# A change to a kernel

A Trainium2 kernel in Tile for eight cores. Each change is traced through the code before it is run; then its result is given, and at the end why.

## The inputs

From the reference program:

~~~python
D_MODEL = 1024
BATCH = 1
SEQ = 512
DEPTH = 1
CHUNK = 64
MEM_LEN = 256
MIX_DIM = D_MODEL
GLA_HEADS = 4
GLA_DV = MIX_DIM // 2 // GLA_HEADS
GLA_DK = GLA_DV // 2
GLA_GATE_RANK = 16
GLA_TAU = 16.0
SB_HEADS = 8
SB_HD = MIX_DIM // 2 // SB_HEADS
SB_BLOCK = 128
MEM_HEADS = 4
MEM_HD = D_MODEL // MEM_HEADS
N_EXPERTS = 32
TOP_K = 4
D_EXPERT = D_MODEL
SWIGLU_LIMIT = 7.0
SWIGLU_ALPHA = 1.702
EXPERT_BLOCK = 128
EPS = 1e-5
Q_G = GLA_HEADS * GLA_DK
V_G = GLA_HEADS * GLA_DV
SB_W = SB_HEADS * SB_HD
IN_SPLITS = (Q_G, Q_G, V_G, GLA_GATE_RANK, V_G, SB_W, SB_W, SB_W)
IN_DIM = sum(IN_SPLITS)
IN_OFFSETS = tuple(int(v) for v in np.cumsum(IN_SPLITS)[:-1])
kernel_name = "hybrid_gla_stickbreak_moe_block"
_drawn_inputs = setup_float32
def setup_float32(seed: int = 0) -> dict:
    key = jax.random.key(0)
    ks = jax.random.split(key, 24)
    def nrm(k, shape, scale):
        return jax.random.normal(k, shape, jnp.float32) * scale
    def gain(k, shape):
        return 1.0 + 0.05 * jax.random.normal(k, shape, jnp.float32)
    L = DEPTH
    return {
        'x': nrm(ks[0], (BATCH, SEQ, D_MODEL), 1.0),
        'mem': nrm(ks[1], (BATCH, MEM_LEN, D_MODEL), 1.0),
        'g_mix': gain(ks[2], (L, D_MODEL)),
        'w_in': nrm(ks[3], (L, D_MODEL, IN_DIM), D_MODEL ** -0.5),
        'w_gla_gate': nrm(ks[4], (L, GLA_GATE_RANK, Q_G), GLA_GATE_RANK ** -0.5),
        'b_gla_gate': nrm(ks[5], (L, Q_G), 0.5),
        'g_gla_head': gain(ks[6], (L, GLA_DV)),
        'w_out': nrm(ks[7], (L, MIX_DIM, D_MODEL), MIX_DIM ** -0.5),
        'g_mem_q': gain(ks[8], (L, D_MODEL)),
        'g_mem_kv': gain(ks[9], (L, D_MODEL)),
        'w_mq': nrm(ks[10], (L, D_MODEL, MEM_HEADS * MEM_HD), D_MODEL ** -0.5),
        'w_mk': nrm(ks[11], (L, D_MODEL, MEM_HEADS * MEM_HD), D_MODEL ** -0.5),
        'w_mv': nrm(ks[12], (L, D_MODEL, MEM_HEADS * MEM_HD), D_MODEL ** -0.5),
        'w_mo': nrm(ks[13], (L, MEM_HEADS * MEM_HD, D_MODEL), (MEM_HEADS * MEM_HD) ** -0.5),
        'g_ffn': gain(ks[14], (L, D_MODEL)),
        'w_router': nrm(ks[15], (L, D_MODEL, N_EXPERTS), D_MODEL ** -0.5),
        'b_router': nrm(ks[16], (L, N_EXPERTS), 0.01),
        'w_gu': nrm(ks[17], (L, N_EXPERTS, D_MODEL, 2 * D_EXPERT), D_MODEL ** -0.5),
        'b_gu': nrm(ks[18], (L, N_EXPERTS, 2 * D_EXPERT), 0.02),
        'w_down': nrm(ks[19], (L, N_EXPERTS, D_EXPERT, D_MODEL), D_EXPERT ** -0.5),
        'b_down': nrm(ks[20], (L, N_EXPERTS, D_MODEL), 0.02),
        'g_final': gain(ks[21], (D_MODEL,)),
    }
def setup_float32(seed=0):
    import zlib
    import numpy as np
    out = dict(_drawn_inputs(seed))
    spreads = {}
    factors = {'b_gu': 5.846, 'b_down': 6.682}
    for name, (base, spread) in spreads.items():
        noise = np.random.default_rng([zlib.crc32(name.encode()), seed]).standard_normal(out[name].shape)
        drawn = base * np.exp(spread * noise) if base else spread * noise
        out[name] = __import__('jax').numpy.asarray(drawn.astype(out[name].dtype))
    for name, factor in factors.items():
        out[name] = (out[name] * factor).astype(out[name].dtype)
    return out
def setup_inputs():
    return {k: jnp.asarray(v).astype(jnp.bfloat16) for k, v in setup_float32(0).items()}
~~~

## The kernel

This version passes the check below.

~~~python
import concourse.bass as bass
import concourse.tile as tile
from concourse import mybir
ACT = mybir.ActivationFunctionType
OP = mybir.AluOpType
AX = mybir.AxisListType
BF = mybir.dt.bfloat16
F32 = mybir.dt.float32
I32 = mybir.dt.int32
FR = mybir.dt.float32r
GROUPS = [list(range(8))]
CAP = 96
EPS = 1e-5
STAGE = None
def input_shard_spec():
    c = ("core_a", "core_b", "hbm")
    return {
        "w_in": (None, c, None),
        "w_mk": (None, None, c),
        "w_mv": (None, None, c),
        "w_gu": (None, c, None, None),
        "b_gu": (None, c, None),
        "w_down": (None, c, None, None),
    }
def kernel(tc, ins, outs):
    nc = tc.nc
    out = outs[0]
    V, S, G, T = nc.vector, nc.scalar, nc.gpsimd, nc.tensor
    last = [None]
    def mm(o, l, r, start=True, stop=True, skip=False):
        last[0] = T.matmul(o, l, r, start=start, stop=stop, skip_group_check=skip)
        return last[0]
    from contextlib import ExitStack
    st = ExitStack()
    st.enter_context(tc.manual_schedule(engines={mybir.EngineType.Activation}))
    const = st.enter_context(tc.tile_pool(name="const", bufs=1, side="left"))
    wexp = st.enter_context(tc.tile_pool(name="wexp", bufs=1, side="left"))
    psum = st.enter_context(tc.tile_pool(name="psum", bufs=7, space=bass.MemoryType.PSUM))
    psw = st.enter_context(tc.tile_pool(name="psw", bufs=1, space=bass.MemoryType.PSUM))
    pwarm = psw.tile([128, 512], F32, name="pwarm")
    wz = const.tile([128, 512], BF, name="wz")
    V.memset(wz[:], 0.0)
    def warm(n):
        with tc.issue_after(last[0].ins):
            for _ in range(n):
                mm(pwarm[:], wz[:, 0:128], wz[:], True, True)
    def ps(shape=None, dt=F32):
        t = psum.tile([128, 512] if dt == F32 else [128, 1024], dt, tag="b", name="b")
        return t
    ident = const.tile([128, 128], BF, name="ident")
    G.memset(ident[:], 0.0)
    G.affine_select(out=ident[:], in_=ident[:], pattern=[[-1, 128]], compare_op=OP.not_equal, fill=1.0, base=0, channel_multiplier=1)
    nones = const.tile([128, 128], BF, name="nones")
    V.memset(nones[:], -1.0)
    ones = const.tile([128, 128], BF, name="ones")
    V.memset(ones[:], 1.0)
    mhalf = const.tile([128, 1], F32, name="mhalf")
    V.memset(mhalf[:], -0.5)
    epst = const.tile([128, 1], F32, name="epst")
    V.memset(epst[:], EPS)
    gfin = const.tile([128, 512], BF, name="gfin")
    gall = const.tile([128, 4, 4], F32, name="gall")
    bgT = const.tile([128, 64], F32, name="bgT")
    bgl = const.tile([128, 64], F32, name="bgl")
    bdn = const.tile([32, 1024], BF, name="bdn")
    dense = ExitStack()
    dp = dense.enter_context(tc.tile_pool(name="dense", bufs=1, side="left"))
    mid = ExitStack()
    bp = mid.enter_context(tc.tile_pool(name="mid", bufs=1, side="right"))
    def dtile(shape, dt, name, tag=None):
        return dp.tile(shape, dt, name=name, tag=tag or name)
    def btile(shape, dt, name, tag=None):
        return bp.tile(shape, dt, name=name, tag=tag or name)
    X = ins["x"][0]
    oc = None
    bulk = []
    def load(o, i):
        d = nc.sync.dma_start(out=o, in_=i)
        if len(bulk) >= 2:
            tc.add_manual_dep(d.ins, bulk[-2].ins.name, mybir.DependencyInfo(mybir.DependencyClass.Sync, mybir.DependencyReason.DATA), reason="bulk")
        bulk.append(d)
        return d
    ident_f = dtile([128, 128], F32, "ident_f")
    V.tensor_copy(ident_f[:], ident[:])
    st1 = btile([128, 8192], BF, "st1", "wmq")
    st2 = btile([128, 8192], BF, "st2", "wout")
    w_raw = st1[:, 0:3088]
    x_sb = st1[:, 4096:8192].rearrange("p (c d) -> p c d", c=4)
    stA = st2[:, 0:2048].rearrange("p (s c) -> p s c", s=8)
    stB = st2[:, 2048:4608].rearrange("p (s c) -> p s c", s=8)
    g8 = dtile([8, 128], BF, "g8")
    wgate = dtile([16, 256], BF, "wgate")
    nc.sync.dma_start(out=w_raw[:, 1552:3088], in_=ins["w_in"][0][:, 1552:3088])
    S.dma_start(out=w_raw[:, 0:1552], in_=ins["w_in"][0][:, 0:1552])
    for c in range(4):
        nc.sync.dma_start(out=x_sb[:, c, :], in_=X[c * 128:(c + 1) * 128, :])
    S.dma_start(out=g8[:], in_=ins["g_mix"][0].rearrange("(k p) -> k p", p=128))
    S.dma_start(out=wgate[:], in_=ins["w_gla_gate"][0])
    S.preload_act_table_set("softplus")
    pid = nc.sync.partition_id()
    oc = pid * 64
    bgate = dtile([128, 64], BF, "bgate")
    nc.sync.dma_start(out=bgate[:], in_=ins["b_gla_gate"][0][bass.ds((pid // 2) * 64, 64)].partition_broadcast(128))
    ghead = dtile([64, 1], BF, "ghead")
    nc.sync.dma_start(out=ghead[:], in_=ins["g_gla_head"][0][bass.ds((pid % 2) * 64, 64)].unsqueeze(1))
    mem_sb = dtile([128, 2, 1024], BF, "mem_sb")
    gkv = dtile([128, 1024], BF, "gkv")
    load(mem_sb[:], ins["mem"][0].rearrange("(c p) d -> p c d", p=128))
    load(gkv[:], ins["g_mem_kv"][0].partition_broadcast(128))
    wmk = dtile([128, 8, 128], BF, "wmk")
    wmv = dtile([128, 8, 128], BF, "wmv")
    load(wmk[:], ins["w_mk"][0].rearrange("(p k) c -> p k c", k=8))
    load(wmv[:], ins["w_mv"][0].rearrange("(p k) c -> p k c", k=8))
    def load_rows(t_, src):
        for q in range(4):
            load(t_[:, 2 * q:2 * q + 2, :], src[q * 256:(q + 1) * 256, :].rearrange("(k p) n -> p k n", p=128))
    def load_expert(e, gu_t, dn_t):
        for q in range(8):
            load(gu_t[:, q, :], ins["w_gu"][0, e][q * 128:(q + 1) * 128, :])
        load_rows(dn_t, ins["w_down"][0, e])
    gu_w, dn_w = {}, {}
    gu_w[0] = wexp.tile([128, 8, 2048], BF, tag="gu", name="gu")
    dn_w[0] = wexp.tile([128, 8, 1024], BF, tag="dn", name="dn")
    for q in range(4):
        load(gu_w[0][:, q, :], ins["w_gu"][0, 0][q * 128:(q + 1) * 128, :])
    xres = btile([128, 512], BF, "xres")
    for h in range(2):
        nc.sync.dma_start(out=xres[h * 64:(h + 1) * 64, :], in_=X[bass.ds(oc, 64), h * 512:(h + 1) * 512])
    gmq = btile([128, 512], BF, "gmq")
    gff = btile([128, 512], BF, "gff")
    for t_, gs_ in ((gmq, ins["g_mem_q"][0]), (gff, ins["g_ffn"][0]), (gfin, ins["g_final"])):
        for h in range(2):
            nc.sync.dma_start(out=t_[h * 64:(h + 1) * 64, :], in_=gs_[h * 512:(h + 1) * 512].partition_broadcast(64))
    wr = btile([128, 8, 32], BF, "wr")
    nc.sync.dma_start(out=wr[:], in_=ins["w_router"][0].rearrange("(k p) e -> p k e", p=128))
    br = btile([1, 32], BF, "br")
    nc.sync.dma_start(out=br[:], in_=ins["b_router"][0:1, :])
    bgu_r = dtile([64, 128], BF, "bgu_r")
    nc.sync.dma_start(out=bgu_r[:], in_=ins["b_gu"][0].rearrange("e (f p) -> (e f) p", p=128))
    nc.sync.dma_start(out=bdn[:], in_=ins["b_down"][0])
    def evac_dump(ap, p0, rows, cols):
        nc.sync.dma_start(out=out[0, p0:p0 + rows, 0:cols], in_=ap)
    def close():
        dense.close()
        mid.close()
        st.close()
    for q in range(4, 8):
        load(gu_w[0][:, q, :], ins["w_gu"][0, 0][q * 128:(q + 1) * 128, :])
    pg = ps(dt=BF)
    T.transpose(pg[0:16, 0:128], w_raw[:, 1024:1040], ident[:])
    wglT = dtile([16, 128], BF, "wglT")
    V.tensor_copy(wglT[:], pg[0:16, 0:128])
    pw = ps()
    mm(pw[:, 0:256], wglT[:], wgate[:])
    V.tensor_copy(stA[:, :, 0:192].rearrange("p s (a c) -> p a s c", a=3), w_raw[:, 1552:3088].rearrange("p (a s c) -> p a s c", a=3, s=8))
    for d in range(2):
        V.tensor_copy(stA[:, d::2, 192:256], w_raw[:, 256:512].rearrange("p (s c) -> p s c", s=4))
    S.copy(out=stB[:, :, 0:64], in_=w_raw[:, 512:1024].rearrange("p (s c) -> p s c", s=8))
    vgx = w_raw[:, 512:1024].rearrange("p (s d c) -> p s d c", d=2, c=64)
    for d in range(2):
        V.tensor_copy(stB[:, d::2, 64:128], vgx[:, :, 1 - d, :])
        S.copy(out=stB[:, d::2, 256:320], in_=w_raw[:, 0:256].rearrange("p (s c) -> p s c", s=4))
        V.tensor_copy(stB[:, d::2, 128:192], pw[:, 0:256].rearrange("p (s c) -> p s c", s=4))
    S.copy(out=stB[:, :, 192:256], in_=w_raw[:, 1040:1552].rearrange("p (s c) -> p s c", s=8))
    wA = st2[:, 4608:6656].rearrange("p (k c) -> p k c", k=8)
    wBt = btile([128, 8, 320], BF, "wBt", "kvR")
    wB = wBt[:]
    with tc.collective(replica_groups=GROUPS, shared_outs=[wA, wB], sems=2) as cc:
        inc = cc.remote_dma_broadcast_einops(wA, stA, remote_sem=cc.sems[0], rearrange="R p S c -> S p R c")
        inc2 = cc.remote_dma_broadcast_einops(wB, stB, remote_sem=cc.sems[1], rearrange="R p S c -> S p R c")
        cc.wait_inc(cc.sems[0], inc, acquire=[wA])
        cc.wait_inc(cc.sems[1], inc2, acquire=[wB])
    trin = const.tile([128, 128], BF, name="trin")
    G.memset(trin[:], -1.0)
    G.affine_select(out=trin[:], in_=trin[:], pattern=[[-1, 128]], compare_op=OP.is_ge, fill=0.0, base=0, channel_multiplier=1)
    negm = const.tile([128, 128], BF, name="negm")
    G.memset(negm[:], 0.0)
    G.affine_select(out=negm[:], in_=negm[:], pattern=[[1, 128]], compare_op=OP.is_gt, fill=-1e30, base=0, channel_multiplier=-1)
    gt = const.tile([128, 128], BF, name="gt")
    G.memset(gt[:], -1.0 / 16)
    G.affine_select(out=gt[:], in_=gt[:], pattern=[[-1, 128]], compare_op=OP.is_gt, fill=0.0, base=0, channel_multiplier=1)
    G.memset(gt[64:128, 0:64], 0.0)
    ustr = const.tile([128, 128], BF, name="ustr")
    G.memset(ustr[:], 1.0)
    G.affine_select(out=ustr[:], in_=ustr[:], pattern=[[1, 128]], compare_op=OP.is_gt, fill=0.0, base=0, channel_multiplier=-1)
    ind = const.tile([128, 2], BF, name="ind")
    V.memset(ind[:], 0.0)
    V.memset(ind[0:64, 0:1], -1.0 / 16)
    V.memset(ind[64:128, 1:2], -1.0 / 16)
    kd2 = dtile([128, 4, 2, 64], BF, "kd2")
    G.memset(kd2[:], 0.0)
    fold = const.tile([128, 128], F32, name="fold")
    G.memset(fold[:], 0.0)
    for b in (0, 64, -64):
        G.affine_select(out=fold[:], in_=fold[:], pattern=[[-1, 128]], compare_op=OP.not_equal, fill=1.0, base=b, channel_multiplier=1)
    selb = const.tile([128, 16], F32, name="selb")
    V.tensor_reduce(out=selb[:], in_=ident[:].rearrange("q (r p) -> q p r", r=8), axis=AX.X, op=OP.add)
    sel = const.tile([128, 4, 64], BF, name="sel")
    V.memset(sel[:], 0.0)
    for j in range(4):
        V.tensor_copy(sel[:, j, j * 16:(j + 1) * 16], selb[:])
    ioti = const.tile([128, CAP], I32, name="ioti")
    G.iota(ioti[:], pattern=[[1, CAP]], base=0, channel_multiplier=0)
    iota = const.tile([128, CAP], BF, name="iota")
    V.tensor_copy(iota[:], ioti[:])
    trf = dtile([128, 2, 128], FR, "trf")
    V.tensor_copy(trf[:, 0, :], trin[:])
    V.tensor_copy(trf[:, 1, :], nones[:])
    pgm = ps(dt=BF)
    T.transpose(pgm[:, 0:8], g8[:], ident[0:8, 0:8])
    gm = dtile([128, 8], F32, "gm")
    V.tensor_copy(gm[:], pgm[:, 0:8])
    ss = dtile([128, 4], F32, "ssx")
    rx = dtile([128, 4], F32, "rx")
    prb = ps()
    xg = dtile([128, 8, 512], FR, "xg", "xg")
    for c in range(4):
        pt = ps(dt=BF)
        for k in range(8):
            T.transpose(pt[:, k * 128:(k + 1) * 128], x_sb[:, c, k * 128:(k + 1) * 128], ident[:])
        V.tensor_tensor(out=xg[:, :, c * 128:(c + 1) * 128], in0=pt[:].rearrange("p (k t) -> p k t", k=8), in1=gm[:].unsqueeze(2).to_broadcast([128, 8, 128]), op=OP.mult)
        junk = dp.tile([128, 1024], BF, tag="junk", name="junk", bufs=1)
        S.activation(out=junk[:], in_=x_sb[:, c, :], func=ACT.Square, accum_out=ss[:, c:c + 1])
    G.tensor_scalar(out=rx[:], in0=ss[:], scalar1=1.0 / 1024, scalar2=EPS, op0=OP.mult, op1=OP.add)
    G.tensor_tensor(out=rx[:], in0=rx[:], in1=mhalf[:].to_broadcast([128, 4]), op=OP.pow)
    gh2 = dtile([64, 1], F32, "gh2")
    V.tensor_scalar(out=gh2[:], in0=ghead[:], scalar1=1.0, scalar2=None, op0=OP.mult)
    mn = dtile([128, 2, 1024], BF, "mn")
    for c in range(2):
        junk = dp.tile([128, 1024], BF, tag="junk", name="junk", bufs=1)
        ss_ = dp.tile([128, 1], F32, tag="ss", name="ss_", bufs=2)
        S.activation(out=junk[:], in_=mem_sb[:, c, :], func=ACT.Square, accum_out=ss_[:])
        r = dp.tile([128, 1], F32, tag="r", name="r", bufs=2)
        G.tensor_scalar(out=r[:], in0=ss_[:], scalar1=1.0 / 1024, scalar2=EPS, op0=OP.mult, op1=OP.add)
        G.tensor_tensor(out=r[:], in0=r[:], in1=mhalf[:], op=OP.pow)
        G.tensor_scalar(out=mn[:, c, :], in0=mem_sb[:, c, :], scalar1=r[:], scalar2=None, op0=OP.mult)
        G.tensor_tensor(out=mn[:, c, :], in0=mn[:, c, :], in1=gkv[:], op=OP.mult)
    wQ = dtile([128, 8, 128], FR, "wQ")
    wC = dtile([128, 8, 320], FR, "wC")
    wD = dtile([128, 8, 128], FR, "wD")
    S.copy(out=wQ[:], in_=wA[:, :, 0:128])
    V.tensor_copy(wC[:, :, 0:128], wA[:, :, 128:256])
    V.tensor_copy(wC[:, 0:4, 128:320], wB[:, 0:4, 0:192])
    S.copy(out=wC[:, 4:8, 128:320], in_=wB[:, 4:8, 0:192])
    G.tensor_copy(out=wD[:], in_=wB[:, :, 192:320])
    wout = btile([128, 8, 1024], BF, "wout", "wout")
    wo = ins["w_out"][0]
    for q in range(2):
        for h in range(2):
            load(wout[h * 64:(h + 1) * 64, 4 * q:4 * q + 4, :], wo[h * 512 + q * 256:h * 512 + (q + 1) * 256, :].rearrange("(r p) n -> p r n", p=64))
    wmq = btile([128, 8, 1024], BF, "wmq", "wmq")
    load_rows(wmq, ins["w_mq"][0])
    load_rows(dn_w[0], ins["w_down"][0, 0])
    warm(8)
    pA = ps()
    for k in range(8):
        mm(pA[:], wQ[:, k, :], xg[:, k, :], k == 0, k == 7)
    for c in range(4):
        mm(prb[:, c * 128:(c + 1) * 128], rx[:, c:c + 1].to_broadcast([128, 128]), ident_f[:])
    rbc = dtile([128, 512], F32, "rbc")
    S.copy(out=rbc[:], in_=prb[:])
    qsT = dtile([64, 512], BF, "qsT")
    ksT = dtile([64, 512], BF, "ksT")
    V.scalar_tensor_tensor(out=qsT[:], in0=pA[0:64, :], scalar=0.125, in1=rbc[0:64, :], op0=OP.mult, op1=OP.mult)
    V.tensor_tensor(out=ksT[:], in0=pA[64:128, :], in1=rbc[64:128, :], op=OP.mult)
    vv = dtile([128, 4, 192], BF, "vv")
    kgf = dtile([128, 4, 64], F32, "kgf")
    glg = dtile([128, 4, 64], F32, "glg")
    def proj_c(c):
        pC = ps()
        for k in range(8):
            mm(pC[:, 0:320], xg[:, k, c * 128:(c + 1) * 128], wC[:, k, :], k == 0, k == 7)
        V.scalar_tensor_tensor(out=glg[:, c, :], in0=pC[:, 256:320], scalar=rx[:, c:c + 1], in1=bgate[:], op0=OP.mult, op1=OP.add)
        V.tensor_scalar(out=kgf[:, c, :], in0=pC[:, 64:128], scalar1=rx[:, c:c + 1], scalar2=None, op0=OP.mult)
        V.tensor_scalar(out=vv[:, c, 64:192], in0=pC[:, 128:256], scalar1=rx[:, c:c + 1], scalar2=None, op0=OP.mult)
        V.tensor_scalar(out=vv[:, c, 0:64], in0=pC[:, 0:64], scalar1=rx[:, c:c + 1], scalar2=None, op0=OP.mult)
    proj_c(0)
    zt = []
    sp = dtile([128, 4, 512], FR, "sp")
    for i in range(4):
        z = ps()
        zt.append(z)
        mm(z[:, i * 128:512], ksT[:, i * 128:(i + 1) * 128], qsT[:, i * 128:512], True, True)
        mm(z[:, i * 128:(i + 1) * 128], ident[:], negm[:], False, True, skip=True)
        S.activation(out=sp[:, i, i * 128:512], in_=z[:, i * 128:512], func=ACT.Softplus)
    for c in range(1, 4):
        proj_c(c)
    spg = dtile([128, 4, 64], BF, "spg")
    S.activation(out=spg[:], in_=glg[:], func=ACT.Softplus, scale=-1.0)
    pB = ps()
    for k in range(8):
        mm(pB[:], wD[:, k, :], xg[:, k, :], k == 0, k == 7)
    rgs = dtile([64, 512], F32, "rgs")
    V.tensor_tensor(out=rgs[:], in0=pB[0:64, :], in1=rbc[0:64, :], op=OP.mult)
    qgT = dtile([64, 512], BF, "qgT")
    V.scalar_tensor_tensor(out=qgT[:], in0=pB[64:128, :], scalar=0.125, in1=rbc[64:128, :], op0=OP.mult, op1=OP.mult)
    spr = dtile([64, 512], F32, "spr")
    S.activation(out=spr[:], in_=rgs[:], func=ACT.Softplus, scale=-1.0)
    S.preload_act_table_set("natural_log_exp_and_others")
    mT = dtile([128, 8, 256], BF, "mT", "mT")
    for c in range(2):
        pt = ps(dt=BF)
        for k in range(8):
            T.transpose(pt[:, k * 128:(k + 1) * 128], mn[:, c, k::8], ident[:])
        S.copy(out=mT[:, :, c * 128:(c + 1) * 128], in_=pt[:].rearrange("p (k t) -> p k t", k=8))
    pd = ps()
    mm(pd[:, 0:256], gt[:], spg[:].rearrange("p c d -> p (c d)"))
    for c in range(4):
        mm(pd[0:64, 256 + 2 * c:258 + 2 * c], spg[:, c, :], ind[:])
    fdec = dtile([128, 256], F32, "fdec")
    S.activation(out=fdec[:], in_=pd[:, 0:256], func=ACT.Exp)
    dec = dtile([64, 64, 8], F32, "dec", "junk")
    S.activation(out=dec[:], in_=pd[0:64, 256:264].unsqueeze(1).to_broadcast([64, 64, 8]), func=ACT.Exp)
    V.memset(dec[:, :, 0:1], 0.0)
    fv = fdec[:].rearrange("p (c d) -> p c d", c=4)
    for b in range(2):
        V.tensor_tensor(out=kd2[b * 64:(b + 1) * 64, :, b, :], in0=kgf[b * 64:(b + 1) * 64], in1=fv[b * 64:(b + 1) * 64], op=OP.mult)
    for i in range(3, -1, -1):
        for j in range(i, 4):
            mm(zt[i][:, j * 128:512], trf[:, 0 if j == i else 1, :], sp[:, j, j * 128:512], False, True, skip=True)
    AT = dtile([128, 4, 512], BF, "AT", "xg")
    for i in (3, 2, 1, 0):
        S.activation(out=AT[:, i, i * 128:512], in_=zt[i][:, i * 128:512], func=ACT.Exp)
    oh = dtile([128, 8, 2, 64], BF, "oh")
    pU = [ps(), ps()]
    stb = dtile([64, 128, 8], BF, "stb")
    for hf in range(2):
        for n in range(8):
            mm(pU[hf][0:64, n:512:8], kd2[:, n // 2, n % 2, :], vv[:, n // 2, 64 + hf * 64:128 + hf * 64])
        V.tensor_tensor_scan(out=stb[:, hf * 64:(hf + 1) * 64, :].rearrange("p v n -> p (v n)"), data0=dec[:].rearrange("p v n -> p (v n)"), data1=pU[hf][0:64, :], initial=0.0, op0=OP.mult, op1=OP.add)
    po = ps()
    for n_, i in enumerate((0, 3, 2, 1)):
        mm(po[64:128, i * 128:512], vv[:, i, 0:64], AT[:, i, i * 128:512], n_ == 0, True, skip=True)
    warm(6)
    pog = ps()
    for n in range(8):
        mm(pog[:, n * 64:(n + 1) * 64], stb[:, :, n], qgT[:, n * 64:(n + 1) * 64])
    sq = dtile([128, 512], BF, "sq")
    S.activation(out=sq[:], in_=pog[:], func=ACT.Square)
    pss = ps()
    mm(pss[0:64, :], ones[:, 0:64], sq[:])
    warm(14)
    V.tensor_tensor(out=rgs[:], in0=pog[0:64, :], in1=rgs[:], op=OP.mult)
    rg = dtile([64, 512], F32, "rg", "wD")
    S.activation(out=rg[:], in_=pss[0:64, :], func=ACT.Ln, scale=1.0 / 128, bias=epst[0:64, :])
    V.scalar_tensor_tensor(out=rg[:], in0=rg[:], scalar=0.5, in1=spr[:], op0=OP.mult, op1=OP.add)
    S.activation(out=rg[:], in_=rg[:], func=ACT.Exp, scale=-1.0)
    of = dtile([128, 512], F32, "of", "wC")
    S.copy(out=of[64:128, :], in_=po[64:128, :])
    V.scalar_tensor_tensor(out=of[0:64, :], in0=rgs[:], scalar=gh2[:], in1=rg[:], op0=OP.mult, op1=OP.mult)
    ofv = of[:].rearrange("p (s t) -> p s t", s=8)
    V.tensor_copy(oh[:, :, 0, :], ofv)
    V.tensor_tensor(out=oh[:, :, 1, :], in0=ofv, in1=oh[:, :, 0, :], op=OP.subtract)
    if STAGE == "oT":
        od = dtile([128, 512], BF, "od")
        V.tensor_copy(od[:], of[:])
        evac_dump(od[:], 0, 128, 512)
        close()
        return
    oR = btile([128, 8, 128], BF, "oR")
    kvR = btile([128, 8, 512], BF, "kvR")
    col = tc.collective(replica_groups=GROUPS, shared_outs=[oR[:], kvR[:]], sems=2)
    cc = col.__enter__()
    inc = cc.remote_dma_broadcast_einops(oR[:], oh[:].rearrange("p s a t -> p s (a t)"), remote_sem=cc.sems[0], rearrange="R p S t -> S p R t")
    pb = ps(dt=BF)
    T.transpose(pb[:, 0:64], bgu_r[:], ident[0:64, 0:64])
    V.tensor_copy(bgT[:], pb[:, 0:64])
    V.tensor_scalar(out=bgl[:], in0=pb[:, 0:64], scalar1=1.0, scalar2=None, op0=OP.add)
    kv = dtile([128, 512], BF, "kv")
    pk = ps()
    for k in range(8):
        mm(pk[:, 0:256], wmk[:, k, :], mT[:, k, :], k == 0, k == 7)
    for mt in range(2):
        for k in range(8):
            mm(pk[:, 256 + mt * 128:384 + mt * 128], mT[:, k, mt * 128:(mt + 1) * 128], wmv[:, k, :], k == 0, k == 7)
    S.copy(out=kv[:], in_=pk[:])
    inc2 = cc.remote_dma_broadcast_einops(kvR[:], kv[:], remote_sem=cc.sems[1], repeat="R p f -> S p R f")
    cc.wait_inc(cc.sems[0], inc, acquire=[oR[:]])
    cc.wait_inc(cc.sems[1], inc2, acquire=[kvR[:]])
    col.__exit__(None, None, None)
    dense.close()
    late = ExitStack()
    lp1 = late.enter_context(tc.tile_pool(name="late1", bufs=1, side="left", reuse_waits="tile"))
    wmo = lp1.tile([128, 8, 1024], BF, tag="wmo", name="wmo")
    load_rows(wmo, ins["w_mo"][0])
    hall = lp1.tile([128, 8, 512], BF, tag="hall", name="hall")
    x3b = lp1.tile([128, 512], F32, name="x3b")
    gu_w[1] = lp1.tile([128, 8, 2048], BF, tag="gu1", name="gu1")
    dn_w[1] = lp1.tile([128, 8, 1024], BF, name="dn1")
    load_expert(1, gu_w[1], dn_w[1])
    def colproj(lhss, w):
        p = ps()
        for n_, (r_, l) in enumerate(lhss):
            for h in range(2):
                mm(p[h * 64:(h + 1) * 64, :], l, w[:, r_, h * 512:(h + 1) * 512], n_ == 0, n_ == len(lhss) - 1, skip=True)
        return p
    def rstd_of(xt, nm):
        junk = bp.tile([128, 512], BF, tag="jk5", name="jk5", bufs=2)
        ss = bp.tile([128, 1], F32, tag="ss", name="ss", bufs=4)
        S.activation(out=junk[:], in_=xt[:], func=ACT.Square, accum_out=ss[:])
        warm(7)
        pf = ps()
        mm(pf[:, 0:1], fold[:], ss[:])
        warm(6)
        r = const.tile([128, 1], F32, name=nm)
        V.tensor_scalar(out=r[:], in0=pf[:, 0:1], scalar1=1.0 / 1024, scalar2=EPS, op0=OP.mult, op1=OP.add)
        G.tensor_tensor(out=r[:], in0=r[:], in1=mhalf[:], op=OP.pow)
        return r
    def transp(src, nm):
        p = ps(dt=BF)
        for c in range(4):
            T.transpose(p[:, c * 128:(c + 1) * 128], src[:, c * 128:(c + 1) * 128], ident[:])
        t = btile([128, 4, 2, 64], BF, nm)
        S.copy(out=t[:], in_=p[:, 0:512].rearrange("p (c h t) -> p c h t", c=4, h=2))
        return t
    pX = colproj([(r_, oR[:, r_, a_ * 64:(a_ + 1) * 64]) for a_ in range(2) for r_ in range(8)], wout)
    x2 = btile([128, 512], F32, "x2")
    V.tensor_tensor(out=x2[:], in0=pX[:], in1=xres[:], op=OP.add)
    r2 = rstd_of(x2, "r2")
    h2 = btile([128, 512], BF, "h2")
    V.scalar_tensor_tensor(out=h2[:], in0=x2[:], scalar=r2[:], in1=gmq[:], op0=OP.mult, op1=OP.mult)
    h2T = transp(h2, "h2T")
    pq = ps()
    for jt in range(8):
        for k in range(8):
            mm(pq[:, jt * 64:(jt + 1) * 64], wmq[:, k, jt * 128:(jt + 1) * 128], h2T[:, k % 4, k // 4, :], k == 0, k == 7)
    qmT = btile([128, 8, 64], BF, "qmT")
    S.activation(out=qmT[:], in_=pq[:].rearrange("p (j t) -> p j t", j=8), func=ACT.Copy, scale=1.0 / 16)
    pS = ps()
    for i in range(2):
        for kk in range(2):
            for hp in range(2):
                jt = 2 * (hp * 2 + i) + kk
                mm(pS[hp * 64:(hp + 1) * 64, i * 256:(i + 1) * 256], qmT[:, jt, :], kvR[:, jt, 0:256], kk == 0, kk == 1, skip=True)
    warm(8)
    nmx = btile([128, 2], F32, "nmx")
    V.tensor_reduce(out=nmx[:], in_=pS[:].rearrange("p (i m) -> p i m", i=2), axis=AX.X, op=OP.max, negate=True)
    pe = btile([128, 2, 256], BF, "pe")
    ls = btile([128, 2], F32, "ls")
    for i in range(2):
        S.activation(out=pe[:, i, :], in_=pS[:, i * 256:(i + 1) * 256], func=ACT.Exp, bias=nmx[:, i:i + 1], accum_out=ls[:, i:i + 1])
    V.reciprocal(out=ls[:], in_=ls[:])
    pn = btile([128, 2, 256], BF, "pn")
    for i in range(2):
        V.tensor_scalar(out=pn[:, i, :], in0=pe[:, i, :], scalar1=ls[:, i:i + 1], scalar2=None, op0=OP.mult)
    pp = ps(dt=BF)
    for i in range(2):
        for mt in range(2):
            o_ = (i * 2 + mt) * 128
            T.transpose(pp[:, o_:o_ + 128], pn[:, i, mt * 128:(mt + 1) * 128], ident[:])
    warm(2)
    pT = btile([128, 4, 128], BF, "pT")
    S.copy(out=pT[:], in_=pp[:, 0:512].rearrange("p (a t) -> p a t", a=4))
    pv = ps()
    for jt in range(8):
        hd_ = jt // 2
        hp, i = hd_ // 2, hd_ % 2
        for mt in range(2):
            mm(pv[:, jt * 64:(jt + 1) * 64], kvR[:, jt, 256 + mt * 128:384 + mt * 128], pT[:, i * 2 + mt, hp * 64:(hp + 1) * 64], mt == 0, mt == 1)
    omT = btile([128, 8, 64], BF, "omT")
    S.copy(out=omT[:], in_=pv[:].rearrange("p (j t) -> p j t", j=8))
    pO = colproj([(r_, omT[:, r_, :]) for r_ in range(8)], wmo)
    x3 = btile([128, 512], F32, "x3")
    V.tensor_tensor(out=x3[:], in0=pO[:], in1=x2[:], op=OP.add)
    if STAGE == "x3":
        d = btile([128, 512], BF, "dump")
        V.tensor_copy(d[:], x3[:])
        evac_dump(d[:], 0, 128, 512)
        d2 = btile([128, 512], BF, "dump2")
        V.tensor_copy(d2[:], x2[:])
        evac_dump(d2[:], 128, 128, 512)
        late.close()
        mid.close()
        st.close()
        return
    r3 = rstd_of(x3, "r3")
    h3f = btile([128, 512], F32, "h3f")
    V.scalar_tensor_tensor(out=h3f[:], in0=x3[:], scalar=r3[:], in1=gff[:], op0=OP.mult, op1=OP.mult)
    h3 = btile([128, 512], BF, "h3")
    S.copy(out=h3[:], in_=h3f[:])
    col = tc.collective(replica_groups=GROUPS, shared_outs=[hall[:], gall[:]], sems=2)
    cc = col.__enter__()
    inc = cc.remote_dma_broadcast_einops(hall[:], h3[:], remote_sem=cc.sems[0], repeat="R (a p) f -> S (R p) a f", sizes={"a": 8})
    h3l = btile([128, 512], BF, "h3l")
    V.tensor_tensor(out=h3l[:], in0=h3f[:], in1=h3[:], op=OP.subtract)
    hTh = transp(h3, "hTh")
    warm(2)
    hTl = transp(h3l, "hTl")
    pl = ps()
    for k in range(8):
        mm(pl[0:64, 0:32], hTh[:, k % 4, k // 4, :], wr[:, k, :], k == 0, False)
    for k in range(8):
        mm(pl[0:64, 0:32], hTl[:, k % 4, k // 4, :], wr[:, k, :], False, False)
    mm(pl[0:64, 0:32], ones[0:1, 0:64], br[:], False, True)
    lg = btile([64, 32], F32, "lg")
    V.tensor_copy(lg[:], pl[0:64, 0:32])
    top = btile([64, 8], F32, "top")
    V.max(out=top[:], in_=lg[:])
    nt = btile([64, 1], F32, "nt")
    V.tensor_scalar(out=nt[:], in0=top[:, 0:1], scalar1=-1.0, scalar2=None, op0=OP.mult)
    eg = btile([64, 32], F32, "eg")
    S.activation(out=eg[:], in_=lg[:], func=ACT.Exp, bias=nt[:])
    em = btile([64, 32], F32, "em")
    gs = btile([64, 1], F32, "gs")
    V.scalar_tensor_tensor(out=em[:], in0=lg[:], scalar=top[:, 3:4], in1=eg[:], op0=OP.is_ge, op1=OP.mult, accum_out=gs[:])
    V.reciprocal(out=gs[:], in_=gs[:])
    gates = btile([64, 32], F32, "gates")
    V.tensor_scalar(out=gates[:], in0=em[:], scalar1=gs[:], scalar2=None, op0=OP.mult)
    inc2 = cc.remote_dma_broadcast_einops(gall[:], gates[:], remote_sem=cc.sems[1], rearrange="R (j p) (S e) -> S (R p) j e", sizes={"j": 4, "e": 4})
    cc.wait_inc(cc.sems[1], inc2, acquire=[gall[:]])
    cc.wait_inc(cc.sems[0], inc, acquire=[hall[:]])
    col.__exit__(None, None, None)
    gb = btile([64, 32], BF, "gb")
    V.tensor_copy(gb[:], gates[:])
    pgt = ps(dt=BF)
    T.transpose(pgt[0:32, 0:64], gb[:], ident[0:64, 0:64])
    gbT = btile([32, 64], BF, "gbT")
    V.tensor_copy(gbT[:], pgt[0:32, 0:64])
    pbd = ps()
    for h in range(2):
        mm(pbd[h * 64:(h + 1) * 64, :], gbT[:], bdn[:, h * 512:(h + 1) * 512], True, True, skip=True)
    V.tensor_tensor(out=x3b[:], in0=pbd[:], in1=x3[:], op=OP.add)
    warm(10)
    mid.close()
    lp = late.enter_context(tc.tile_pool(name="late2", bufs=1, side="right", reuse_waits="tile"))
    gu_w[2] = lp.tile([128, 8, 2048], BF, name="gu2")
    dn_w[2] = lp.tile([128, 8, 1024], BF, name="dn2")
    load_expert(2, gu_w[2], dn_w[2])
    S.preload_act_table_set("exp_and_others")
    msk = lp1.tile([128, 4, 4], BF, name="msk")
    V.tensor_scalar(out=msk[:], in0=gall[:], scalar1=0.0, scalar2=None, op0=OP.is_gt)
    thou = lp1.tile([1, 16], BF, name="thou")
    V.memset(thou[:], 1024.0)
    pp_ = ps()
    pos = pp_[:, 0:16].rearrange("p (j e) -> p j e", j=4)
    mm(pp_[:, 0:16], ones[0:1, :], thou[:], True, True)
    mm(pp_[:, 0:16], ustr[:], msk[:].rearrange("p j e -> p (j e)"), False, True, skip=True)
    for j in range(3):
        for j2 in range(j + 1, 4):
            mm(pos[:, j2, :], ones[:], msk[:, j, :], False, True, skip=True)
    posm = lp1.tile([128, 4, 4], F32, name="posm")
    V.scalar_tensor_tensor(out=posm[:], in0=msk[:], scalar=-1024.0, in1=pos, op0=OP.mult, op1=OP.add)
    P = lp.tile([128, 4, 4, CAP], BF, name="P")
    Pw = lp.tile([128, 4, 4, CAP], BF, name="Pw")
    for e in range(4):
        for j in range(4):
            V.tensor_scalar(out=P[:, e, j, :], in0=iota[:], scalar1=posm[:, j, e:e + 1], scalar2=None, op0=OP.is_equal)
    yp = lp1.tile([128, 2, 4, 1024], BF, tag="wmo", name="yp")
    y = yp[0:CAP, 0]
    part = yp[:, 1]
    PT = lp.tile([CAP, 4, 512], BF, name="PT")
    for e in range(4):
        if e == 3:
            gu_w[3] = wexp.tile([128, 8, 2048], BF, tag="gu", name="gu")
            dn_w[3] = wexp.tile([128, 8, 1024], BF, tag="dn", name="dn")
            load_expert(3, gu_w[3], dn_w[3])
        gu, dn = gu_w[e], dn_w[e]
        hT = lp1.tile([128, 8, CAP], BF, tag="hT", name="hT", bufs=2)
        for q in range(2):
            pH = ps()
            for c in range(4):
                for j in range(4):
                    mm(pH[:, c * CAP:(c + 1) * CAP], hall[:, q * 4 + j, c * 128:(c + 1) * 128], P[:, e, j, :], j == 0, j == 3)
            S.copy(out=hT[:, q * 4:(q + 1) * 4, :], in_=pH[:, 0:4 * CAP].rearrange("p (c s) -> p c s", c=4))
        for j in range(4):
            V.tensor_scalar(out=Pw[:, e, j, :], in0=iota[:], scalar1=posm[:, j, e:e + 1], scalar2=gall[:, j, e:e + 1], op0=OP.is_equal, op1=OP.mult)
        actT = lp1.tile([128, 8, CAP], BF, tag="actT", name="actT", bufs=2)
        for q in range(2):
            gc = lp1.tile([128, 4, CAP], F32, tag="gc", name="gc", bufs=1)
            lc = lp1.tile([128, 4, CAP], F32, tag="lc", name="lc", bufs=1)
            for part_ in range(2):
                pG = ps()
                for c in range(4):
                    ft = part_ * 8 + q * 4 + c
                    for k in range(8):
                        mm(pG[:, c * CAP:(c + 1) * CAP], gu[:, k, ft * 128:(ft + 1) * 128], hT[:, k, :], k == 0, k == 7)
                for c in range(4):
                    ft = part_ * 8 + q * 4 + c
                    b = (bgT if part_ == 0 else bgl)[:, e * 16 + ft:e * 16 + ft + 1]
                    V.tensor_scalar(out=(gc if part_ == 0 else lc)[:, c, :], in0=pG[:, c * CAP:(c + 1) * CAP], scalar1=b, scalar2=7.0 + part_, op0=OP.add, op1=OP.min)
            tn = lp1.tile([128, 4, CAP], F32, tag="tn", name="tn", bufs=1)
            S.activation(out=tn[:], in_=gc[:], func=ACT.Tanh, scale=0.851)
            V.scalar_tensor_tensor(out=lc[:], in0=lc[:], scalar=-6.0, in1=gc[:], op0=OP.max, op1=OP.mult)
            V.tensor_scalar(out=tn[:], in0=tn[:], scalar1=1.0, scalar2=0.5, op0=OP.add, op1=OP.mult)
            V.tensor_tensor(out=actT[:, q * 4:(q + 1) * 4, :], in0=tn[:], in1=lc[:], op=OP.mult)
        for h in range(2):
            pY = ps()
            for f in range(8):
                mm(pY[0:CAP, :], actT[:, f, :], dn[:, f, h * 512:(h + 1) * 512], f == 0, f == 7)
            S.copy(out=y[:, e, h * 512:(h + 1) * 512], in_=pY[0:CAP, :])
        pPT = ps(dt=BF)
        for j in range(4):
            T.transpose(pPT[0:CAP, j * 128:(j + 1) * 128], Pw[:, e, j, :], ident[:])
        S.copy(out=PT[:, e, :], in_=pPT[0:CAP, 0:512])
    for j in range(4):
        for h in range(2):
            pc = ps()
            for e in range(4):
                mm(pc[:], PT[:, e, j * 128:(j + 1) * 128], y[:, e, h * 512:(h + 1) * 512], e == 0, e == 3)
            if h == 0:
                S.copy(out=part[:, j, 0:512], in_=pc[:])
            else:
                V.tensor_copy(part[:, j, 512:1024], pc[:])
    rf = lp1.tile([128, 16, 1024], BF, tag="gu1", name="rf")
    recv = rf[:, 0:4, :]
    fin = rf[:, 4:8, :].rearrange("p a b -> p (a b)").rearrange("p (q r f) -> p q r f", q=2, r=8)
    col = tc.collective(replica_groups=GROUPS, shared_outs=[recv, rf[:, 4:8, :]], sems=6)
    cc = col.__enter__()
    for j in range(4):
        inc = cc.remote_dma_broadcast_einops(recv[:, j, :], part[:, j, :], remote_sem=cc.sems[j], rearrange="R (S p) f -> S (R p) f")
    for j in range(4):
        cc.wait_inc(cc.sems[j], inc, acquire=[recv[:, j, :]])
    pR = ps()
    for j in range(4):
        for h in range(2):
            mm(pR[h * 64:(h + 1) * 64, :], sel[:, j, :], recv[:, j, h * 512:(h + 1) * 512], j == 0, j == 3, skip=True)
    x4 = lp.tile([128, 512], F32, name="x4")
    V.tensor_tensor(out=x4[:], in0=pR[:], in1=x3b[:], op=OP.add)
    jk = lp.tile([128, 512], BF, name="jk")
    ss4 = lp.tile([128, 1], F32, name="ss4")
    S.activation(out=jk[:], in_=x4[:], func=ACT.Square, accum_out=ss4[:])
    pf = ps()
    mm(pf[:, 0:1], fold[:], ss4[:])
    r4 = lp.tile([128, 1], F32, name="r4")
    V.tensor_scalar(out=r4[:], in0=pf[:, 0:1], scalar1=1.0 / 1024, scalar2=EPS, op0=OP.mult, op1=OP.add)
    G.tensor_tensor(out=r4[:], in0=r4[:], in1=mhalf[:], op=OP.pow)
    ov = out[0].rearrange("(r t) (h q f) -> q h t r f", t=64, h=2, q=2)
    yo = lp.tile([128, 2, 256], BF, name="yo")
    for q in range(2):
        V.scalar_tensor_tensor(out=yo[:, q, :], in0=x4[:, q * 256:(q + 1) * 256], scalar=r4[:], in1=gfin[:, q * 256:(q + 1) * 256], op0=OP.mult, op1=OP.mult)
        inc = cc.remote_dma_broadcast_einops(fin[:, q], yo[:, q, :], remote_sem=cc.sems[4 + q], repeat="R p f -> S p R f")
    for q in range(2):
        cc.wait_inc(cc.sems[4 + q], inc, acquire=[fin[:, q]])
    col.__exit__(None, None, None)
    for q in range(2):
        nc.sync.dma_start(out=ov[q, 0], in_=fin[0:64, q])
        nc.scalar.dma_start(out=ov[q, 1], in_=fin[64:128, q])
    late.close()
    st.close()
~~~

## The check

Each version is built for the chip and then run in the instruction-level simulator with its race detector on. The run must end, and the outputs must be finite and agree with the reference within bounds. A version can fail by a data race, a semaphore race, a deadlock, NaN or inf, wrong values, a read of memory that it has not written, or a refusal by the build. The simulator fills memory that was never written with NaN and refuses most reads of bytes that still belong to an earlier tile. Tile gives a tile its slot at its first write; tiles of one tag take their slots in the order in which the code first writes them, while other ready work may be reordered; a deadlock over slots is found when the kernel is built.

## Change 1, to the kernel above

~~~diff
--- before.py
+++ after.py
@@ -538,6 +538,20 @@
     for j in range(3):
         for j2 in range(j + 1, 4):
             mm(pos[:, j2, :], ones[:], msk[:, j, :], False, True, skip=True)
+    pct = ps()
+    mm(pct[0:1, 0:16], ones[:, 0:1], msk[:].rearrange("p j e -> p (j e)"))
+    cntf = lp1.tile([1, 4], F32, name="cntf")
+    V.tensor_reduce(out=cntf[:], in_=pct[0:1, 0:16].rearrange("p (j e) -> p e j", j=4), axis=AX.X, op=OP.add)
+    cnti = lp1.tile([1, 4], I32, name="cnti")
+    V.tensor_scalar(out=cnti[:], in0=cntf[:], scalar1=1.0, scalar2=float(CAP), op0=OP.max, op1=OP.min)
+    sreg = []
+    for e in range(4):
+        cv = nc.values_load(cnti[0:1, e:e + 1], engines=[mybir.EngineType.PE], min_val=1, max_val=CAP)
+        r_ = T.shape_register(e)
+        T.move_shape([r_], [[(1, cv)]])
+        sreg.append(r_)
+    def dyn(ap, e):
+        return ap.shape_from_register(sreg[e])
     posm = lp1.tile([128, 4, 4], F32, name="posm")
     V.scalar_tensor_tensor(out=posm[:], in0=msk[:], scalar=-1024.0, in1=pos, op0=OP.mult, op1=OP.add)
     P = lp.tile([128, 4, 4, CAP], BF, name="P")
@@ -573,7 +587,7 @@
                 for c in range(4):
                     ft = part_ * 8 + q * 4 + c
                     for k in range(8):
-                        mm(pG[:, c * CAP:(c + 1) * CAP], gu[:, k, ft * 128:(ft + 1) * 128], hT[:, k, :], k == 0, k == 7)
+                        mm(dyn(pG[:, c * CAP:(c + 1) * CAP], e), gu[:, k, ft * 128:(ft + 1) * 128], dyn(hT[:, k, :], e), k == 0, k == 7)
                 for c in range(4):
                     ft = part_ * 8 + q * 4 + c
                     b = (bgT if part_ == 0 else bgl)[:, e * 16 + ft:e * 16 + ft + 1]
~~~

### Trace

1. The hunks, in diff order.
 - Hunk 1a: `pct = ps()` takes one more PSUM slot of tag `b` (7 bufs), and a matmul writes `pct[0:1, 0:16]`.
 - Hunk 1b: `cntf` [1,4] F32 and `cnti` [1,4] I32 are new tiles in `lp1`, written by VectorE.
 - Hunk 1c: `values_load` brings each of the four counts into a PE value `cv`. `T.shape_register(e)` with `T.move_shape` stores the shape `[[(1, cv)]]`, and `dyn` attaches it to an access pattern.
 - Hunk 2: the gate/up matmul now has a dynamic free size on its output `pG[:, c*CAP:(c+1)*CAP]` and on its moving operand `hT[:, k, :]`. The stationary operand, the start/stop flags and the later readers are unaltered.

2. The count matmul. `mm(pct[0:1, 0:16], ones[:, 0:1], msk...)` uses a stationary operand of [128,1] and a moving operand of [128,16], both BF16 in SBUF, so the output is [1,16] F32. `ones` was set to 1.0 at the start, and `msk` was written by `is_gt` from `gall` just above. The sums are at most 128 per (j, e) and are exact in F32. The group is one matmul with start=True in its own bank, so it cannot clear the bits of `pp_`, which is a different live tile. All 16 columns read by the reduce are written.

3. The reduce. `pct[0:1, 0:16].rearrange("p (j e) -> p e j", j=4)` reduced over X gives [1,4], which is the shape of `cntf`. It has one PSUM input and a 4-byte SBUF output, legal for VectorE. Then `cnti = min(max(cntf, 1), 96)` is converted to I32. Nothing is left unwritten before the loads, which read elements 0 to 3.

4. Could the extra tile break slot rotation? `pp_` is still live for `posm`, and `pct` comes next. The readers of `pct` (the reduce) and of `pp_` (the `posm` instruction) need no later PSUM tile. With seven slots, two live at once form no cycle. SBUF growth is two tiny tiles.

5. The registers. The trip e=0 loads `cnti[0:1, 0:1]` on PE with bounds 1..96, and the clamp in step 3 keeps the value inside them. e=1, 2 and 3 do the same on their own registers 0..3, and `dyn(…, e)` picks register e. No register is rewritten later. The load reads an SBUF tile that VectorE wrote, a dependency Tile tracks from the tile access. The Trainium skill does not say how PE handles shape registers. Nothing printed shows the build refusing them.

6. What the dynamic matmul writes. For e=0, q=0, part_=0 the loop has c=0..3 and k=0..7. Output and moving operand both start at the same place as before, with n = cv columns at step 1. For c=0 the written columns are 0..n-1, for c=1 they are 96..96+n-1, and for c=3 they are 288..288+n-1. Does `k == 0` on c=1 spoil c=0? As the Trainium skill states in its PSUM page, `first_mm` clears has_written bits over the whole bank but not the data, and the c=0 group has already finished at k=7. The accumulation of the written columns is therefore right.

7. What the readers take. The next lines are
 `V.tensor_scalar(out=(gc ...)[:, c, :], in0=pG[:, c * CAP:(c + 1) * CAP], scalar1=b, ...)`.
 They still read all 96 columns of every c. Who writes columns n..95? `pG` comes from `ps()`, which only calls `psum.tile` and does no memset, and the dynamic matmul is the only writer of this tile. So if n < 96, those columns have no writer in this tile.

8. Is n < 96 actually reached? Routing keeps the top 4 of 32 experts for each of 512 tokens (64 per core, 8 cores), giving 2048 assignments apart from ties. If all 32 experts had at least 96 there would have to be 3072. So some experts must hold fewer than 96. The average is 64, for which c=0 leaves columns 64..95 unwritten, c=1 leaves 160..191, and so on. This is independent of scheduling.

9. What sits in those columns? The seven banks of tag `b` have served many earlier tiles, `pX`, `pq`, `pO`, `pH` among them, several spanning all 512 columns. So the bytes belong to an earlier tile of the slot, not to `pG`. The simulator refuses a read of such bytes. Had they never been written at all, they would hold NaN. In both cases the VectorE read is the first bad event.

10. Could the padding be harmless in value? A slot at or above n has no token, so `Pw` and thus the `PT` rows are zero there, and finite garbage in `y` would be multiplied by 0. That argument concerns the final sum only; the refusal happens earlier, at the read in step 7. It does show that wrong values are not the likely outcome.

11. The other readers. `hT` is written in full by `S.copy` from a `pH` whose matmuls still use all of CAP, so the dynamic read of `hT` takes a written prefix. `actT`, `pY` and `pPT` keep their static shapes and are downstream of the faulty read.

12. One point against step 9: a build-time view of `pG` may regard the full 96 columns as written, since the slice passed to `dyn` covers them. That would let the build succeed and order the instructions. It does not create the missing run-time writes, which the simulator follows by bytes.

13. Weighing. The counting chain, registers and bank use close. The certain fault is the VectorE read of `pG` columns n..95 that no matmul of the tile wrote, forced by 2048 < 3072. A build refusal of the shape register is possible but nothing printed supports it. The forecast is a refused read of another tile's leftover PSUM bytes in the first expert with fewer than 96 tokens.

Verdict before the run: it reads memory that it has not written, or goes out of bounds (chance of passing: 10 in 100).

### Result

The version read memory that it had not written, or went out of bounds.

~~~text
concourse.bass_interp.WorkerFailure: Worker process crashed during simulation: 1 (exit code 1), 2 (exit code 1), 3 (exit code 1), 4 (exit code 1), 5 (exit code 1), 6 (exit code 1), 7 (exit code 1), 8 (exit code 1)
Worker 1 raised RuntimeError: Attempt to read data for psum tensor b_1126 (id: 48) accessed memory that's potentially conflicting with
- b_795 (line 48, id: 34)
(The other workers' errors are in this exception's `raised`, and on stderr.)
~~~

## Trying a fix

Steps 7 and 9 found this fault. In Worker 1's line, `b_1126` (id 48) is likely a `pG`, and `b_795` (id 34) is the slot's earlier tile. Line 48 belongs to `b_795`. A `V.memset` of all four CAP-wide blocks gives the unwritten columns a writer and keeps every matmul dynamic.

~~~diff
--- before.py
+++ after.py
@@ -585,4 +585,5 @@
             for part_ in range(2):
                 pG = ps()
+                V.memset(pG[:, 0:4 * CAP], 0.0)
                 for c in range(4):
                     ft = part_ * 8 + q * 4 + c
~~~

All 384 columns of `pG` that VectorE reads now belong to it. Each group starts with k == 0, so live columns are overwritten and padding stays zero until finite bias is added; `Pw` gives it zero weight. There are 16 new memsets and no new space. VectorE now takes the slot first, which may alter scheduling. The remaining risk is a hidden fault in the order of shape-register moves and matmuls, so a pass is likely but not sure. Chance of passing: 82 in 100.

The patched version passed the check.

The run confirms that a zeroed `pG` ends the refusal, and that shape registers and dynamic matmuls then give values within bounds; the patched version was not run on a chip. The patch cures the fault. It adds a dependency: each `pG`'s matmuls wait for its memset. "keeps every matmul dynamic" is too wide: `pH` and `pY` matmuls are static. A static k == 0 matmul could fill the padding instead.

## Why change 1 failed

In most reads, every element that a reader takes must have been written through the tile that it reads; bytes left by an earlier tile of the tag do not count. The rule comes from the check and the message. Before the change the static matmul wrote all 96 columns of each block.

By the code a chip would likely not suffer (not run): `PT` is zero for padding slots, so finite leftovers vanish. On that reading only the checker objects.

The trace in hindsight. Step 7, with the count in step 8, decided it. Step 9 named the refusal that came.

Step 11 says `actT`, `pY` and `pPT` "are downstream of the faulty read"; `pPT` is transposed from `Pw`, built from `iota`, `posm` and `gall`, so no `pG` data reaches it.

The results settle step 5's open doubt: the registers and dynamic shapes built, and the patched version passed with them. They also fit step 12, a view the trace itself marked as possible. As for step 10, the patched version puts zeros in the padding of `pG`, to which the finite bias is then added.

To carry over. When a matmul's output is shortened by a run-time shape, check that every reader of that PSUM tile takes only the shortened part, or that another write to the same tile fills the rest before they read it.
